# A change to a kernel

A Trainium2 kernel in Tile for eight cores. Each change is traced through the code before it is run; then its result is given, and at the end why.

## The inputs

From the reference program:

~~~python
D_MODEL = 1024
BATCH = 1
SEQ = 256
DEPTH = 2
HEAD_DIM = 64
N_HEADS_A = 8
N_HEADS_B = 8
N_HEADS = N_HEADS_A + N_HEADS_B
ROPE_THETA = 10000.0
DILATED_PATTERNS = ((128, 1), (512, 4), (2048, 16))
QBLK = 64
GRID_W = 64
NA_ROWS = 8
NA_COLS = 16
POOL_WINDOWS = (2, 4, 8, 16)
N_POOL = len(POOL_WINDOWS)
POOL_CH = D_MODEL // N_POOL
N_EXPERTS = 16
N_EXPERT_GROUPS = 4
EXPERTS_PER_GROUP = N_EXPERTS // N_EXPERT_GROUPS
TOP_K = 2
D_EXPERT = D_MODEL
EBLK = 256
N_EVEN = (DEPTH + 1) // 2
N_ODD = DEPTH // 2
DEEPNORM_ALPHA = (2.0 * DEPTH) ** 0.25
DEEPNORM_BETA = (8.0 * DEPTH) ** -0.25
LN_EPS = 1e-5
NEG_INF = -1e30
kernel_name = 'hybrid_dilated_neighbourhood_pool_moe_encoder'
_drawn_inputs = setup_float32
def setup_float32(seed: int = 0) -> dict:
    key = jax.random.key(0)
    ks = jax.random.split(key, 13)
    d = D_MODEL
    x = jax.random.normal(ks[0], (BATCH, SEQ, d), jnp.float32)
    w_in = jax.random.normal(ks[1], (N_EVEN, d, 3 * d), jnp.float32) * d ** -0.5
    w_out = jax.random.normal(ks[2], (N_EVEN, d, d), jnp.float32) * (d ** -0.5 * DEEPNORM_BETA)
    rpb = jax.random.normal(ks[3], (N_EVEN, N_HEADS_B, 2 * NA_ROWS - 1, 2 * NA_COLS - 1), jnp.float32) * 0.1
    pool_w = jax.random.normal(ks[4], (N_ODD, N_POOL, POOL_CH, POOL_CH), jnp.float32) * (POOL_CH ** -0.5 * DEEPNORM_BETA)
    pool_scale = 1.0 + 0.1 * jax.random.normal(ks[5], (N_ODD, d), jnp.float32)
    router_w = jax.random.normal(ks[6], (d, N_EXPERTS), jnp.float32) * d ** -0.5
    router_bias = 0.01 * jax.random.normal(ks[7], (N_EXPERTS,), jnp.float32)
    moe_w1 = jax.random.normal(ks[8], (DEPTH, N_EXPERTS, d, D_EXPERT), jnp.float32) * d ** -0.5
    moe_w3 = jax.random.normal(ks[9], (DEPTH, N_EXPERTS, d, D_EXPERT), jnp.float32) * d ** -0.5
    moe_w2 = jax.random.normal(ks[10], (DEPTH, N_EXPERTS, D_EXPERT, d), jnp.float32) * (D_EXPERT ** -0.5 * DEEPNORM_BETA)
    ln_g = 1.0 + 0.05 * jax.random.normal(ks[11], (DEPTH, 2, d), jnp.float32)
    ln_b = 0.02 * jax.random.normal(ks[12], (DEPTH, 2, d), jnp.float32)
    return {'x': x, 'w_in': w_in, 'w_out': w_out, 'rpb': rpb, 'pool_w': pool_w,
            'pool_scale': pool_scale, 'router_w': router_w, 'router_bias': router_bias,
            'moe_w1': moe_w1, 'moe_w3': moe_w3, 'moe_w2': moe_w2, 'ln_g': ln_g, 'ln_b': ln_b}
def setup_float32(seed=0):
    import zlib
    import numpy as np
    out = dict(_drawn_inputs(seed))
    spreads = {}
    factors = {'rpb': 3.012}
    for name, (base, spread) in spreads.items():
        noise = np.random.default_rng([zlib.crc32(name.encode()), seed]).standard_normal(out[name].shape)
        drawn = base * np.exp(spread * noise) if base else spread * noise
        out[name] = __import__('jax').numpy.asarray(drawn.astype(out[name].dtype))
    for name, factor in factors.items():
        out[name] = (out[name] * factor).astype(out[name].dtype)
    return out
def setup_inputs():
    return {k: jnp.asarray(v).astype(jnp.bfloat16) for k, v in setup_float32(0).items()}
~~~

## The kernel

This version passes the check below.

~~~python
import numpy as np
import ml_dtypes
import concourse.bass as bass
from concourse import mybir
BF = mybir.dt.bfloat16
F32 = mybir.dt.float32
ACT = mybir.ActivationFunctionType
ALU = mybir.AluOpType
AX = mybir.AxisListType
ALPHA = float((2.0 * 2) ** 0.25)
EPS = 1e-5 / (ALPHA * ALPHA)
NEG = -1e30
CAP = 64
RING = 56
WR = 18
def input_shard_spec():
    m = ("core_a", "core_b", "hbm")
    return {
        "rpb": (None, m, None, None),
        "moe_w1": (None, m, None, None),
        "moe_w3": (None, m, None, None),
        "moe_w2": (None, m, None, None),
    }
def _bf(a):
    return np.ascontiguousarray(np.asarray(a, np.float32).astype(ml_dtypes.bfloat16))
def _tables():
    t = {}
    t["ident"] = _bf(np.eye(128))
    flip = np.zeros((128, 128), np.float32)
    for b in range(2):
        for i in range(64):
            flip[b * 64 + i, b * 64 + 63 - i] = 1.0
    tri = (np.arange(128)[:, None] <= np.arange(128)[None, :]).astype(np.float32)
    ones = np.ones((128, 128), np.float32)
    mean = np.full((128, 128), 1.0 / 1024, np.float32)
    iota = np.broadcast_to(np.arange(1, CAP + 1, dtype=np.float32), (128, CAP))
    p = np.arange(128)[:, None]
    d = np.abs(np.arange(384)[None, :] - 128 - p)
    cnt = (d <= 64).astype(int) + (d % 4 == 0) + (d % 16 == 0)
    lc = np.where(cnt > 0, np.log(np.maximum(cnt, 1)), NEG).astype(np.float32)
    hi = lc.astype(ml_dtypes.bfloat16).astype(np.float32)
    lo = np.where(cnt > 0, lc - hi, 0.0)
    qc = np.arange(128)[:, None] % 64
    kc = np.arange(64)[None, :]
    cs = np.clip(qc - 8, 0, 48)
    mb = np.where((kc >= cs) & (kc < cs + 16), 0.0, NEG)
    t["early"] = _bf(np.concatenate([flip, mb, hi, lo], axis=1))
    t["late"] = _bf(np.concatenate([tri, ones, mean, iota], axis=1))
    pos = np.arange(256, dtype=np.float32)
    inv = (10000.0 ** (-np.arange(0, 64, 2, dtype=np.float32) / 64)).astype(np.float32)
    ang = (inv[:, None] * pos[None, :]).astype(np.float32)
    c, s = np.cos(ang), np.sin(ang)
    t["rope"] = np.ascontiguousarray(
        np.concatenate([np.concatenate([c, c], 0), np.concatenate([-s, s], 0)], 1).astype(np.float32))
    sel = np.zeros((8, 128, 2, 48), np.float32)
    pa = np.zeros((8, 48, 4, 32), np.float32)
    for core in range(8):
        for pp in range(128):
            for tt in range(2):
                j = 32 * (pp // 16) + 16 * tt + pp % 16 - (32 * core - 8)
                if 0 <= j < 48:
                    sel[core, pp, tt, j] = 1.0
        for g, w in enumerate((2, 4, 8, 16)):
            for i in range(32):
                tok = 32 * core + i
                lo_, hi_ = max(tok - w // 2, 0), min(tok + w // 2, 256)
                for k in range(lo_, hi_):
                    pa[core, k - (32 * core - 8), g, i] += 1.0 / (hi_ - lo_)
                pa[core, i + 8, g, i] -= 1.0
    t["sel"] = _bf(sel.reshape(8, 128, 96))
    t["pa"] = _bf(pa.reshape(8, 48, 128))
    return t
def kernel(tc, ins, outs):
    nc = tc.nc
    out = outs[0]
    tabs = {k: nc.inline_tensor(v, name="c_" + k) for k, v in _tables().items()}
    groups = [list(range(8))]
    with tc.sbuf_pool(name="sb", bufs=1) as sb, tc.sbuf_pool(name="ring", bufs=RING) as ring, \
            tc.psum_pool(name="pf", bufs=6) as pf, tc.psum_pool(name="pt", bufs=2) as pt:
        def S(shape, dt, name):
            return sb.tile(shape, dt, name=name)
        def bank():
            return pf.tile([128, 512], F32, name="b")
        def tbank():
            return pt.tile([128, 1024], BF, name="t")
        ident = S([128, 128], BF, "ident")
        xnat = S([128, 2, 1024], BF, "xnat")
        win = S([128, 3, 8, 2, 64], BF, "win")
        early = S([128, 128 + 64 + 768], BF, "early")
        late = S([128, 448], BF, "late")
        rope = S([64, 2, 256], F32, "rope")
        rpbt = S([128, 2, 4, 64], BF, "rpbt")
        wout = S([128, 1024], BF, "wout")
        xown = S([32, 1024], BF, "xown")
        selt = S([128, 2, 48], BF, "selt")
        pat = S([48, 4, 32], BF, "pat")
        prow = S([8, 1024], BF, "prow")
        rw = S([128, 8, 16], BF, "rw")
        rb = S([32, 16], BF, "rb")
        pscale = S([1, 1024], BF, "pscale")
        pw = S([128, 4, 2, 256], BF, "pw")
        flip, mb = early[:, 0:128], early[:, 128:192]
        mhi, mlo = early[:, 192:576], early[:, 576:960]
        tri, ones, mean_m, iota = late[:, 0:128], late[:, 128:256], late[:, 256:384], late[:, 384:448]
        x = ins["x"][0]
        nc.scalar.dma_start(out=ident[:], in_=tabs["ident"][:])
        for t in range(2):
            nc.sync.dma_start(out=xnat[:, t, :], in_=x[128 * t:128 * t + 128, :])
        nc.scalar.dma_start(out=rope[:].rearrange("p a b -> p (a b)"), in_=tabs["rope"][:])
        nc.scalar.dma_start(out=early[:], in_=tabs["early"][:])
        tc.keep_in_program_order(nc.scalar.preload_act_table_set("natural_log_exp_and_others"))
        pid = nc.sync.partition_id()
        wv = ins["w_in"][0].rearrange("(db p) (th ab h e) -> th p db ab h e", p=128, th=3, ab=2, h=8)
        def load_win(th):
            for ab in range(2):
                nc.sync.dma_start(out=win[:, th, :, ab, :],
                                  in_=wv[th][:, :, ab, bass.ds(pid, 1), :].rearrange("p db h e -> p db (h e)"))
        load_win(0)
        load_win(1)
        rp = ins["rpb"][:]
        for qr in range(4):
            src = bass.AP(tensor=rp.tensor, offset=(7 - qr) * 31 - 48, ap=[[1, 64], [31, 4], [1, 64]])
            nc.sync.dma_start(out=rpbt[64 * (qr % 2):64 * (qr % 2) + 64, qr // 2, :, :], in_=src)
        load_win(2)
        for ab in range(2):
            nc.sync.dma_start(out=wout[64 * ab:64 * ab + 64, :],
                              in_=ins["w_out"][0][512 * ab:512 * ab + 512, :]
                              .rearrange("(h e) d -> h e d", h=8)[bass.ds(pid, 1), :, :].rearrange("h e d -> (h e) d"))
        def load_mid():
            nc.sync.dma_start(out=xown[:], in_=x.rearrange("(r q) d -> r q d", r=8)[bass.ds(pid, 1), :, :]
                              .rearrange("r q d -> (r q) d"))
            nc.sync.dma_start(out=late[:], in_=tabs["late"][:])
            nc.sync.dma_start(out=prow[0:4, :], in_=ins["ln_g"][:].rearrange("a b d -> (a b) d"))
            nc.sync.dma_start(out=prow[4:8, :], in_=ins["ln_b"][:].rearrange("a b d -> (a b) d"))
            nc.sync.dma_start(out=pscale[:], in_=ins["pool_scale"][:])
            nc.sync.dma_start(out=rw[:], in_=ins["router_w"][:].rearrange("(a p) e -> p a e", p=128))
            rbs = ins["router_bias"][:]
            nc.sync.dma_start(out=rb[:], in_=bass.AP(tensor=rbs.tensor, offset=0, ap=[[0, 32], [1, 16]]))
        def load_late():
            nc.sync.dma_start(out=selt[:].rearrange("p a b -> p (a b)"),
                              in_=tabs["sel"][bass.ds(pid, 1), :, :].rearrange("o p f -> (o p) f"))
            nc.sync.dma_start(out=pat[:].rearrange("p a b -> p (a b)"),
                              in_=tabs["pa"][bass.ds(pid, 1), :, :].rearrange("o p f -> (o p) f"))
            nc.sync.dma_start(out=pw[:], in_=ins["pool_w"][0].rearrange("g (cc p) e -> p g cc e", p=128))
        order = []
        for layer in range(2):
            for e in range(2):
                for nm in ("moe_w1", "moe_w3"):
                    for db in range(8):
                        order.append((layer, nm, e, db, 0))
            for half in range(2):
                for kk in range(4):
                    for e in range(2):
                        order.append((layer, "moe_w2", e, kk, half))
        pieces = {}
        state = {"n": 0, "hist": []}
        def feed(k):
            while state["n"] < min(k, len(order)):
                key = order[state["n"]]
                layer, nm, e, a, half = key
                t = ring.tile([128, 1024], BF, name="w")
                w = ins[nm][layer, e]
                if nm == "moe_w2":
                    i = nc.sync.dma_start(
                        out=t[:].rearrange("p (k f) -> p k f", k=2),
                        in_=w[256 * a:256 * a + 256, 512 * half:512 * half + 512].rearrange("(k p) f -> p k f", p=128))
                else:
                    i = nc.sync.dma_start(out=t[:], in_=w[128 * a:128 * a + 128, :])
                h = state["hist"]
                if len(h) >= 4:
                    tc.add_manual_dep(i.ins if hasattr(i, "ins") and hasattr(i.ins, "name") else i, h[-4].name,
                                      mybir.DependencyInfo(mybir.DependencyClass.Sync, mybir.DependencyReason.DATA),
                                      reason="meter the weight stream")
                h.append(i.ins if hasattr(i, "ins") and hasattr(i.ins, "name") else i)
                pieces[key] = t
                state["n"] += 1
        feed(4)
        load_mid()
        feed(48)
        load_late()
        feed(RING)
        send = [S([128, 272, 4], BF, f"send{h}") for h in range(2)]
        recv = [[S([128, 8, 4 * w], BF, f"recv{i}{h}") for h in range(2)] for i, w in enumerate((32, 48, 32))]
        xtok = [S([128, 2, 1024], BF, f"xtok{i}") for i in range(2)]
        gsb = [S([128, 2, 2], F32, f"gsb{i}") for i in range(2)]
        fin = [S([128, 1024], BF, f"fin{t}") for t in range(2)]
        eps = S([128, 1], F32, "eps")
        nc.vector.memset(eps[:], EPS)
        for h in range(2):
            nc.gpsimd.memset(send[h][:], 0.0)
        shared = [b[:] for b in sum(recv, []) + xtok + gsb + fin]
        with tc.collective(replica_groups=groups, shared_outs=shared, sems=12) as cc:
            sems = list(cc.sems)
            def a2a(step, h, win_tok):
                b = send[h][:]
                off = 0 if win_tok == 48 else 32
                src = bass.AP(tensor=b.tensor, offset=b.offset + off, ap=[list(b.ap[0]), [128, 8], [1, win_tok * 4]])
                dst, sem = recv[step][h], sems[2 * step + h]
                n = cc.remote_dma_broadcast_einops(dst[:], src, remote_sem=sem, rearrange="R p S f -> S p R f")
                cc.wait_inc(sem, n, acquire=[dst[:]])
            def warm(k):
                ps = bank()
                for _ in range(k):
                    tc.keep_in_program_order(nc.tensor.matmul(ps[:, 0:256], lhsT=ident[:], rhs=xnat[:, 0, 0:256],
                                                              start=True, stop=True))
            xT = S([128, 8, 256], BF, "xT")
            for t in range(2):
                ps = tbank()
                for db in range(8):
                    nc.tensor.transpose(ps[:, db * 128:db * 128 + 128], xnat[:, t, db * 128:db * 128 + 128], ident[:])
                eng = nc.vector.tensor_copy if t == 0 else nc.scalar.copy
                eng(xT[:, :, t * 128:t * 128 + 128], ps[:].rearrange("p (a b) -> p a b", a=8))
            qk = S([128, 2, 256], BF, "qk")
            t1, t2 = S([64, 256], F32, "t1"), S([64, 256], F32, "t2")
            for th in range(2):
                psq, psr = bank(), bank()
                for db in range(8):
                    nc.tensor.matmul(psq[:, 0:256], lhsT=win[:, th, db, :, :].rearrange("p a e -> p (a e)"),
                                     rhs=xT[:, db, :], start=db == 0, stop=db == 7)
                for db in range(8):
                    for hf in range(2):
                        nc.tensor.matmul(psr[32 * hf:32 * hf + 32, 0:256],
                                         lhsT=win[:, th, db, 0, 32 - 32 * hf:64 - 32 * hf], rhs=xT[:, db, :],
                                         start=db == 0, stop=db == 7)
                sc = 0.125 if th == 0 else 1.0
                nc.scalar.activation(qk[64:128, th, :], psq[64:128, 0:256], ACT.Copy, scale=sc)
                nc.vector.scalar_tensor_tensor(t1[:], psq[0:64, 0:256], sc, rope[:, 0, :], op0=ALU.mult, op1=ALU.mult)
                nc.vector.scalar_tensor_tensor(t2[:], psr[0:64, 0:256], sc, rope[:, 1, :], op0=ALU.mult, op1=ALU.mult)
                nc.vector.tensor_tensor(qk[0:64, th, :], t1[:], t2[:], op=ALU.add)
            pss, mx, sm = {}, {}, {}
            for hd in (1, 0):
                for t in range(2):
                    pss[hd, t] = bank()
                    o = pss[hd, t][:, 0:256]
                    base = 64 * hd
                    nc.tensor.matmul(o, lhsT=qk[base:base + 64, 0, t * 128:t * 128 + 128],
                                     rhs=qk[base:base + 64, 1, :], start=True, stop=False)
                    if hd == 0:
                        off = 128 - 128 * t
                        nc.tensor.matmul(o, lhsT=ident[:], rhs=mhi[:, off:off + 256], start=False, stop=False)
                        nc.tensor.matmul(o, lhsT=ident[:], rhs=mlo[:, off:off + 256], start=False, stop=True)
                    else:
                        nc.tensor.matmul(o, lhsT=flip, rhs=rpbt[:, t, :, :].rearrange("p a b -> p (a b)"),
                                         start=False, stop=False)
                        mbb = bass.AP(tensor=mb.tensor, offset=mb.offset, ap=[list(mb.ap[0]), [0, 4], [1, 64]])
                        nc.tensor.matmul(o, lhsT=ident[:], rhs=mbb, start=False, stop=True)
            vsb = S([128, 2, 128], BF, "vsb")
            psv = bank()
            for t in range(2):
                for db in range(8):
                    nc.tensor.matmul(psv[:, t * 128:t * 128 + 128], lhsT=xT[:, db, t * 128:t * 128 + 128],
                                     rhs=win[:, 2, db, :, :].rearrange("p a e -> p (a e)"), start=db == 0, stop=db == 7)
            pr = {}
            for hd in (1, 0):
                for t in range(2):
                    m, a_ = S([128, 1], F32, f"mx{hd}{t}"), S([128, 1], F32, f"sm{hd}{t}")
                    p_ = S([128, 256], BF, f"pr{hd}{t}")
                    nc.vector.tensor_reduce(m[:], pss[hd, t][:, 0:256], axis=AX.X, op=ALU.max, negate=True)
                    nc.scalar.activation(p_[:], pss[hd, t][:, 0:256], ACT.Exp, bias=m[:], scale=1.0, accum_out=a_[:])
                    sm[hd, t], pr[hd, t] = a_, p_
            nc.scalar.copy(vsb[:].rearrange("p a b -> p (a b)"), psv[:, 0:256])
            pso = bank()
            for hd in (1, 0):
                ptp = tbank()
                for t in range(2):
                    nc.vector.reciprocal(sm[hd, t][:], sm[hd, t][:])
                    nc.vector.tensor_scalar(pr[hd, t][:], pr[hd, t][:], sm[hd, t][:], None, op0=ALU.mult)
                    for kt in range(2):
                        nc.tensor.transpose(ptp[:, kt * 256 + t * 128:kt * 256 + t * 128 + 128],
                                            pr[hd, t][:, kt * 128:kt * 128 + 128], ident[:])
                pT = S([128, 2, 256], BF, f"pT{hd}")
                nc.vector.tensor_copy(pT[:].rearrange("p a b -> p (a b)"), ptp[:, 0:512])
                for kt in range(2):
                    nc.tensor.matmul(pso[64 * hd:64 * hd + 64, 0:256], lhsT=vsb[:, kt, 64 * hd:64 * hd + 64],
                                     rhs=pT[:, kt, :], start=kt == 0, stop=kt == 1)
            osb = S([128, 256], BF, "osb")
            nc.vector.tensor_copy(osb[:], pso[:, 0:256])
            def evac_send(ps, db0, scale, eng):
                j = db0 % 4
                dst = send[db0 // 4][:, 8:264, j:j + 2].rearrange("p t d -> p d t")
                src = ps[:].rearrange("p (d t) -> p d t", d=2)
                if eng == 0:
                    nc.vector.tensor_scalar(dst, src, scale, None, op0=ALU.mult)
                else:
                    nc.scalar.activation(dst, src, ACT.Copy, scale=scale)
            for dp in range(4):
                ps = bank()
                for k in range(2):
                    nc.tensor.matmul(ps[:, k * 256:k * 256 + 256],
                                     lhsT=wout[:, (2 * dp + k) * 128:(2 * dp + k) * 128 + 128], rhs=osb[:],
                                     start=True, stop=True)
                evac_send(ps, 2 * dp, 1.0 / ALPHA, dp % 2)
                if dp == 1:
                    a2a(0, 0, 32)
            warm(10)
            a2a(0, 1, 32)
            pps = tbank()
            for db in range(8):
                nc.tensor.transpose(pps[:, db * 8:db * 8 + 8], prow[:, db * 128:db * 128 + 128], ident[0:8, 0:8])
            prm = S([128, 8, 8], F32, "prm")
            nc.vector.tensor_copy(prm[:], pps[:, 0:64].rearrange("p (b r) -> p r b", r=8))
            def bc(row, n):
                a = prm[:, row, :]
                return bass.AP(tensor=a.tensor, offset=a.offset, ap=[list(a.ap[0]), [4, 2], [0, n], [1, 4]])
            def layer_norm(z, n, row, tag, warm1, warm2):
                zz = [S([128, 2, 48, 4], BF, f"zz{h}")[:, :, 0:n, :] for h in range(2)]
                nc.vector.tensor_copy(zz[0][:, 0, :, :], z[0])
                nc.scalar.activation(zz[1][:, 1, :, :], z[1], ACT.Square)
                nc.scalar.activation(zz[0][:, 1, :, :], z[0], ACT.Square)
                nc.vector.tensor_copy(zz[1][:, 0, :, :], z[1])
                warm(warm1)
                ps = bank()
                st = ps[:, 0:2 * n].rearrange("p (a n) -> p a n", a=2)
                for db in range(8):
                    nc.tensor.matmul(st, lhsT=mean_m, rhs=zz[db // 4][:, :, :, db % 4], start=db == 0, stop=db == 7)
                mu, m2 = S([128, 48], F32, "mu")[:, 0:n], S([128, 48], F32, "m2")[:, 0:n]
                zm = S([128, 2, 48, 4], F32, "zm")[:, :, 0:n, :]
                def bt(a, halves):
                    ap = [list(a.ap[0]), [1, n], [0, 4]]
                    return bass.AP(tensor=a.tensor, offset=a.offset, ap=ap[:1] + [[0, 2]] * halves + ap[1:])
                nc.scalar.activation(m2[:], st[:, 0, :], ACT.Square)
                nc.vector.tensor_copy(mu[:], st[:, 0, :])
                nc.vector.tensor_tensor(m2[:], st[:, 1, :], m2[:], op=ALU.subtract)
                nc.vector.tensor_scalar(m2[:], m2[:], 0.0, None, op0=ALU.max)
                nc.scalar.activation(m2[:], m2[:], ACT.Ln, bias=eps[:])
                nc.scalar.activation(m2[:], m2[:], ACT.Exp, scale=-0.5)
                for h in range(2):
                    nc.vector.tensor_tensor(zm[:, h, :, :], z[h], bt(mu[:], 0), op=ALU.subtract)
                nc.vector.tensor_tensor(zm[:], zm[:], bc(row, n), op=ALU.mult)
                nc.vector.tensor_tensor(zm[:], zm[:], bt(m2[:], 1), op=ALU.mult)
                xo = S([128, 2, n, 4], BF, "xo" + tag)
                nc.vector.tensor_tensor(xo[:], zm[:], bc(4 + row, n), op=ALU.add)
                warm(warm2)
                return xo
            def zbanks(n):
                return [bank()[:, 0:4 * n].rearrange("p (n d) -> p n d", d=4) for _ in range(2)]
            def rs_sum(z, step, n):
                for h in range(2):
                    for r in range(8):
                        nc.tensor.matmul(z[h].rearrange("p n d -> p (n d)"), lhsT=ident[:], rhs=recv[step][h][:, r, :],
                                         start=False, stop=r == 7, skip_group_check=True)
            def token_major(xo, n, split):
                ps = [tbank(), tbank()]
                o = S([48, 1024], BF, "tm")[0:n, :]
                for db in range(8):
                    nc.tensor.transpose(ps[db // 4][0:n, (db % 4) * 128:(db % 4) * 128 + 128],
                                        xo[:, db // 4, :, db % 4], ident[:])
                nc.scalar.copy(o[:, 0:512], ps[0][0:n, 0:512])
                (nc.vector.tensor_copy if split else nc.scalar.copy)(o[:, 512:1024], ps[1][0:n, 0:512])
                return o
            def allgather(sem, mine, dst):
                return sum(cc.remote_dma_broadcast_einops(dst[t], mine[16 * t:16 * t + 16, :], remote_sem=sem,
                                                          repeat="R p f -> S (R p) f") for t in range(2))
            def router(xo, layer):
                tag = ""
                ps = bank()
                for db in range(8):
                    nc.tensor.matmul(ps[0:32, 0:16], lhsT=xo[:, db // 4, :, db % 4], rhs=rw[:, db, :], start=db == 0, stop=db == 7)
                aff, sel = S([32, 16], F32, "aff" + tag), S([32, 16], F32, "sel" + tag)
                nc.scalar.activation(aff[:], ps[0:32, 0:16], ACT.Exp, scale=-1.0)
                tm = token_major(xo, 32, False)
                warm(WR)
                tc.keep_in_program_order(nc.scalar.preload_act_table_set("silu_and_others"))
                nc.vector.tensor_scalar(aff[:], aff[:], 1e30, 1.0, op0=ALU.min, op1=ALU.add)
                nc.vector.reciprocal(aff[:], aff[:])
                ext = S([32, 4, 2, 4], F32, "ext")
                def rep2(a):
                    return bass.AP(tensor=a.tensor, offset=a.offset, ap=[list(a.ap[0]), [4, 4], [0, 2], [1, 4]])
                nc.vector.tensor_tensor(ext[:], rep2(aff[:]), rep2(rb[:]), op=ALU.add)
                e = ext[:]
                lo = bass.AP(tensor=e.tensor, offset=e.offset, ap=[list(e.ap[0]), [8, 4], [0, 2], [1, 4]])
                hi = bass.AP(tensor=e.tensor, offset=e.offset + 1, ap=[list(e.ap[0]), [8, 4], [1, 2], [1, 4]])
                pr8 = S([32, 4, 2, 4], F32, "pr8")
                nc.vector.tensor_tensor(pr8[:], lo, hi, op=ALU.add)
                gs, gm = S([32, 4], F32, "gs" + tag), S([32, 1], F32, "gm" + tag)
                nc.vector.tensor_reduce(gs[:], pr8[:], axis=AX.XY, op=ALU.max)
                nc.vector.tensor_reduce(gm[:], gs[:], axis=AX.X, op=ALU.max)
                nc.vector.tensor_scalar(gs[:], gs[:], gm[:], -1e4, op0=ALU.is_lt, op1=ALU.mult)
                g = gs[:]
                gb = bass.AP(tensor=g.tensor, offset=g.offset, ap=[list(g.ap[0]), [1, 4], [0, 4]])
                nc.vector.tensor_tensor(sel[:].rearrange("p (g e) -> p g e", g=4), ext[:, :, 0, :], gb, op=ALU.add)
                m8 = S([32, 8], F32, "m8" + tag)
                nc.vector.max(m8[:], sel[:])
                gate, gsum = S([32, 16], F32, "gate" + tag), S([32, 1], F32, "gsum" + tag)
                nc.vector.scalar_tensor_tensor(gate[:], sel[:], m8[:, 1:2], aff[:], op0=ALU.is_ge, op1=ALU.mult,
                                               accum_out=gsum[:])
                nc.vector.reciprocal(gsum[:], gsum[:])
                nc.vector.tensor_scalar(gate[:], gate[:], gsum[:], 1.0 / ALPHA, op0=ALU.mult, op1=ALU.mult)
                n2 = 0
                for t in range(2):
                    n2 += cc.remote_dma_broadcast_einops(gsb[layer][:, t, :], gate[16 * t:16 * t + 16, :],
                                                         remote_sem=sems[6 + layer], rearrange="R p (S e) -> S (R p) e")
                xn = allgather(sems[8 + layer], tm, [xtok[layer][:, t, :] for t in range(2)])
                cc.wait_inc(sems[6 + layer], n2, acquire=[gsb[layer][:]])
                cc.wait_inc(sems[8 + layer], xn, acquire=[xtok[layer][:]])
            def moe(layer):
                tag = ""
                g, xt = gsb[layer], xtok[layer]
                msk = S([128, 2, 2], BF, "msk" + tag)
                nc.vector.tensor_scalar(msk[:], g[:], 0.0, None, op0=ALU.is_gt)
                ps = bank()
                nc.tensor.matmul(ps[:, 2:4], lhsT=tri, rhs=msk[:, 0, :], start=True, stop=True)
                nc.tensor.matmul(ps[:, 4:6], lhsT=tri, rhs=msk[:, 1, :], start=True, stop=False)
                nc.tensor.matmul(ps[:, 4:6], lhsT=ones, rhs=msk[:, 0, :], start=False, stop=True)
                pos = S([128, 4], F32, "pos" + tag)
                nc.vector.tensor_tensor(pos[:], ps[:, 2:6], msk[:].rearrange("p t e -> p (t e)"), op=ALU.mult)
                G, GG = S([128, 4, CAP], BF, "G" + tag), S([128, 4, CAP], BF, "GG" + tag)
                def b64(a):
                    return bass.AP(tensor=a.tensor, offset=a.offset, ap=[list(a.ap[0]), [1, 4], [0, CAP]])
                io = bass.AP(tensor=iota.tensor, offset=iota.offset, ap=[list(iota.ap[0]), [0, 4], [1, CAP]])
                nc.vector.tensor_tensor(G[:], io, b64(pos[:]), op=ALU.is_equal)
                nc.vector.tensor_tensor(GG[:], G[:], b64(g[:].rearrange("p t e -> p (t e)")), op=ALU.mult)
                xe = S([128, 8, 128], BF, "xe" + tag)
                for hb in range(2):
                    ps = bank()
                    for k in range(4):
                        db = hb * 4 + k
                        for t in range(2):
                            nc.tensor.matmul(ps[:, k * 128:k * 128 + 128], lhsT=xt[:, t, db * 128:db * 128 + 128],
                                             rhs=G[:, 2 * t:2 * t + 2, :].rearrange("p e s -> p (e s)"),
                                             start=t == 0, stop=t == 1)
                    if hb == 0:
                        nc.vector.tensor_copy(xe[:, 0:4, :].rearrange("p a b -> p (a b)"), ps[:])
                    else:
                        nc.scalar.copy(xe[:, 4:8, :].rearrange("p a b -> p (a b)"), ps[:])
                stp = tbank()
                for t in range(2):
                    nc.tensor.transpose(stp[:, t * 128:t * 128 + 128],
                                        GG[:, 2 * t:2 * t + 2, :].rearrange("p e s -> p (e s)"), ident[:])
                sT = S([128, 8, 2, 16], BF, "sT" + tag)
                nc.vector.tensor_copy(sT[:].rearrange("p r t q -> p t r q"),
                                      stp[:, 0:256].rearrange("p (t r q) -> p t r q", t=2, r=8))
                if layer == 0:
                    scale_pool()
                hts = []
                for e in range(2):
                    banks = []
                    for nm in ("moe_w1", "moe_w3"):
                        ps = bank()
                        for db in range(8):
                            w = pieces[(layer, nm, e, db, 0)]
                            for hb in range(8):
                                nc.tensor.matmul(ps[:, hb * 64:hb * 64 + 64], lhsT=w[:, hb * 128:hb * 128 + 128],
                                                 rhs=xe[:, db, e * 64:e * 64 + 64], start=db == 0 and hb == 0,
                                                 stop=db == 7, skip_group_check=True)
                            if layer == 0:
                                feed(RING + order.index((layer, nm, e, db, 0)) + 1)
                        banks.append(ps)
                    sl, hT = S([128, 512], F32, "sl"), S([128, 8, 64], BF, f"hT{e}" + tag)
                    nc.scalar.activation(sl[:], banks[0][:], ACT.Silu)
                    nc.vector.tensor_tensor(hT[:].rearrange("p a b -> p (a b)"), sl[:], banks[1][:], op=ALU.mult)
                    hts.append(hT)
                tc.keep_in_program_order(nc.scalar.preload_act_table_set("natural_log_exp_and_others"))
                y = S([128, 1024], BF, "y")
                for half in range(2):
                    ps = bank()
                    for kk in range(4):
                        for k in range(2):
                            for e in range(2):
                                w = pieces[(layer, "moe_w2", e, kk, half)]
                                kb = 2 * kk + k
                                nc.tensor.matmul(ps[64 * e:64 * e + 64, :], lhsT=hts[e][:, kb, :],
                                                 rhs=w[:, k * 512:k * 512 + 512], start=kb == 0, stop=kb == 7,
                                                 skip_group_check=True)
                        if layer == 0:
                            feed(RING + order.index((layer, "moe_w2", 1, kk, half)) + 1)
                    nc.vector.tensor_copy(y[:, half * 512:half * 512 + 256], ps[:, 0:256])
                    nc.scalar.copy(y[:, half * 512 + 256:half * 512 + 512], ps[:, 256:512])
                    for dp in range(2):
                        ps = bank()
                        for k in range(2):
                            db = half * 4 + dp * 2 + k
                            nc.tensor.matmul(ps[:, k * 256:k * 256 + 256], lhsT=y[:, db * 128:db * 128 + 128],
                                             rhs=sT[:].rearrange("p r t q -> p (r t q)"), start=True, stop=True)
                        evac_send(ps, half * 4 + dp * 2, 1.0, dp)
                    if half == 1:
                        warm(10)
                    a2a(1 + layer, half, 48 if layer == 0 else 32)
            def scale_pool():
                psc = [bank(), bank()]
                scr = S([128, 1024], BF, "scr")
                for k in range(2):
                    nc.tensor.matmul(psc[k][:], lhsT=ones[0:1, :], rhs=pscale[:, 512 * k:512 * k + 512], start=True, stop=True)
                    nc.scalar.activation(scr[:, 512 * k:512 * k + 512], psc[k][:], ACT.Copy, scale=1.0 / ALPHA)
                for c in range(2):
                    nc.gpsimd.tensor_tensor(pw[:, :, c, :], pw[:, :, c, :], scr[:].rearrange("p (g e) -> p g e", g=4), op=ALU.mult)
            z = zbanks(32)
            for db in range(8):
                nc.tensor.matmul(z[db // 4][:, :, db % 4], lhsT=xown[:, db * 128:db * 128 + 128], rhs=ident[0:32, 0:32],
                                 start=db % 4 == 0, stop=False, skip_group_check=True)
            rs_sum(z, 0, 32)
            xo = layer_norm(z, 32, 0, "a", 3, 13)
            router(xo, 0)
            moe(0)
            z = zbanks(48)
            for db in range(8):
                for t in range(2):
                    nc.tensor.matmul(z[db // 4][:, :, db % 4], lhsT=xtok[0][:, t, db * 128:db * 128 + 128],
                                     rhs=selt[:, t, :], start=db % 4 == 0 and t == 0, stop=False, skip_group_check=True)
            rs_sum(z, 1, 48)
            x1 = layer_norm(z, 48, 1, "b", 3, 14)
            xw = S([48, 4, 256], BF, "xw")
            for gp in range(2):
                ps = bank()
                for k in range(2):
                    g = 2 * gp + k
                    for c in range(2):
                        nc.tensor.matmul(ps[0:48, k * 256:k * 256 + 256], lhsT=x1[:, gp, :, 2 * k + c], rhs=pw[:, g, c, :],
                                         start=c == 0, stop=c == 1)
                (nc.vector.tensor_copy if gp else nc.scalar.copy)(
                    xw[:, 2 * gp:2 * gp + 2, :].rearrange("p a b -> p (a b)"), ps[0:48, :])
            z = zbanks(32)
            for h in range(2):
                nc.tensor.matmul(z[h].rearrange("p n d -> p (n d)"), lhsT=ident[:],
                                 rhs=x1[:, h, 8:40, :].rearrange("p n d -> p (n d)"), start=True, stop=False,
                                 skip_group_check=True)
                for j in range(4):
                    db = 4 * h + j
                    nc.tensor.matmul(z[h][:, :, j], lhsT=xw[:, db // 2, (db % 2) * 128:(db % 2) * 128 + 128],
                                     rhs=pat[:, db // 2, :], start=False, stop=j == 3, skip_group_check=True)
            x2 = layer_norm(z, 32, 2, "c", 1, 13)
            router(x2, 1)
            moe(1)
            z = zbanks(32)
            for h in range(2):
                nc.tensor.matmul(z[h].rearrange("p n d -> p (n d)"), lhsT=ident[:], rhs=x2[:, h, :, :].rearrange("p n d -> p (n d)"),
                                 start=True, stop=False, skip_group_check=True)
            rs_sum(z, 2, 32)
            xf = layer_norm(z, 32, 3, "d", 2, 13)
            tm = token_major(xf, 32, True)
            ns = [cc.remote_dma_broadcast_einops(fin[t][:], tm[16 * t:16 * t + 16, :], remote_sem=sems[10 + t],
                                                 repeat="R p f -> S (R p) f") for t in range(2)]
            for t in range(2):
                cc.wait_inc(sems[10 + t], ns[t], acquire=[fin[t][:]])
                nc.sync.dma_start(out=out[0].rearrange("(r t q) d -> t r q d", r=8, t=2)[t], in_=fin[t][:])
~~~

## The check

Each version is built for the chip and then run in the instruction-level simulator with its race detector on. The run must end, and the outputs must be finite and agree with the reference within bounds. A version can fail by a data race, a semaphore race, a deadlock, NaN or inf, wrong values, a read of memory that it has not written, or a refusal by the build. The simulator fills memory that was never written with NaN and refuses most reads of bytes that still belong to an earlier tile. Tile gives a tile its slot at its first write; tiles of one tag take their slots in the order in which the code first writes them, while other ready work may be reordered; a deadlock over slots is found when the kernel is built.

## Change 1, to the kernel above

~~~diff
--- before.py
+++ after.py
@@ -11,7 +11,8 @@
 EPS = 1e-5 / (ALPHA * ALPHA)
 NEG = -1e30
 CAP = 64
-RING = 56
+RING = 52
+ENG = mybir.EngineType
 WR = 18
 def input_shard_spec():
     m = ("core_a", "core_b", "hbm")
@@ -76,6 +77,7 @@
     tabs = {k: nc.inline_tensor(v, name="c_" + k) for k, v in _tables().items()}
     groups = [list(range(8))]
     with tc.sbuf_pool(name="sb", bufs=1) as sb, tc.sbuf_pool(name="ring", bufs=RING) as ring, \
+            tc.sbuf_pool(name="spill", bufs=2) as spill, \
             tc.psum_pool(name="pf", bufs=6) as pf, tc.psum_pool(name="pt", bufs=2) as pt:
         def S(shape, dt, name):
             return sb.tile(shape, dt, name=name)
@@ -154,18 +156,19 @@
                         order.append((layer, "moe_w2", e, kk, half))
         pieces = {}
         state = {"n": 0, "hist": []}
+        def load_piece(eng, t, key):
+            layer, nm, e, a, half = key
+            w = ins[nm][layer, e]
+            if nm == "moe_w2":
+                return eng.dma_start(
+                    out=t[:].rearrange("p (k f) -> p k f", k=2),
+                    in_=w[256 * a:256 * a + 256, 512 * half:512 * half + 512].rearrange("(k p) f -> p k f", p=128))
+            return eng.dma_start(out=t[:], in_=w[128 * a:128 * a + 128, :])
         def feed(k):
             while state["n"] < min(k, len(order)):
                 key = order[state["n"]]
-                layer, nm, e, a, half = key
                 t = ring.tile([128, 1024], BF, name="w")
-                w = ins[nm][layer, e]
-                if nm == "moe_w2":
-                    i = nc.sync.dma_start(
-                        out=t[:].rearrange("p (k f) -> p k f", k=2),
-                        in_=w[256 * a:256 * a + 256, 512 * half:512 * half + 512].rearrange("(k p) f -> p k f", p=128))
-                else:
-                    i = nc.sync.dma_start(out=t[:], in_=w[128 * a:128 * a + 128, :])
+                i = load_piece(nc.sync, t, key)
                 h = state["hist"]
                 if len(h) >= 4:
                     tc.add_manual_dep(i.ins if hasattr(i, "ins") and hasattr(i.ins, "name") else i, h[-4].name,
@@ -393,86 +396,125 @@
                 xn = allgather(sems[8 + layer], tm, [xtok[layer][:, t, :] for t in range(2)])
                 cc.wait_inc(sems[6 + layer], n2, acquire=[gsb[layer][:]])
                 cc.wait_inc(sems[8 + layer], xn, acquire=[xtok[layer][:]])
-            def moe(layer):
-                tag = ""
-                g, xt = gsb[layer], xtok[layer]
-                msk = S([128, 2, 2], BF, "msk" + tag)
-                nc.vector.tensor_scalar(msk[:], g[:], 0.0, None, op0=ALU.is_gt)
-                ps = bank()
-                nc.tensor.matmul(ps[:, 2:4], lhsT=tri, rhs=msk[:, 0, :], start=True, stop=True)
-                nc.tensor.matmul(ps[:, 4:6], lhsT=tri, rhs=msk[:, 1, :], start=True, stop=False)
-                nc.tensor.matmul(ps[:, 4:6], lhsT=ones, rhs=msk[:, 0, :], start=False, stop=True)
-                pos = S([128, 4], F32, "pos" + tag)
-                nc.vector.tensor_tensor(pos[:], ps[:, 2:6], msk[:].rearrange("p t e -> p (t e)"), op=ALU.mult)
-                G, GG = S([128, 4, CAP], BF, "G" + tag), S([128, 4, CAP], BF, "GG" + tag)
-                def b64(a):
-                    return bass.AP(tensor=a.tensor, offset=a.offset, ap=[list(a.ap[0]), [1, 4], [0, CAP]])
-                io = bass.AP(tensor=iota.tensor, offset=iota.offset, ap=[list(iota.ap[0]), [0, 4], [1, CAP]])
+            io = bass.AP(tensor=iota.tensor, offset=iota.offset, ap=[list(iota.ap[0]), [0, 4], [1, CAP]])
+            def b64(a):
+                return bass.AP(tensor=a.tensor, offset=a.offset, ap=[list(a.ap[0]), [1, 4], [0, CAP]])
+            def dispatch(pos, g, xt):
+                G, GG = S([128, 4, CAP], BF, "G"), S([128, 4, CAP], BF, "GG")
                 nc.vector.tensor_tensor(G[:], io, b64(pos[:]), op=ALU.is_equal)
                 nc.vector.tensor_tensor(GG[:], G[:], b64(g[:].rearrange("p t e -> p (t e)")), op=ALU.mult)
-                xe = S([128, 8, 128], BF, "xe" + tag)
+                xe = S([128, 8, 2 * CAP], BF, "xe")
                 for hb in range(2):
                     ps = bank()
                     for k in range(4):
                         db = hb * 4 + k
                         for t in range(2):
-                            nc.tensor.matmul(ps[:, k * 128:k * 128 + 128], lhsT=xt[:, t, db * 128:db * 128 + 128],
+                            nc.tensor.matmul(ps[:, k * 2 * CAP:(k + 1) * 2 * CAP], lhsT=xt[:, t, db * 128:db * 128 + 128],
                                              rhs=G[:, 2 * t:2 * t + 2, :].rearrange("p e s -> p (e s)"),
                                              start=t == 0, stop=t == 1)
-                    if hb == 0:
-                        nc.vector.tensor_copy(xe[:, 0:4, :].rearrange("p a b -> p (a b)"), ps[:])
-                    else:
-                        nc.scalar.copy(xe[:, 4:8, :].rearrange("p a b -> p (a b)"), ps[:])
+                    (nc.scalar.copy if hb else nc.vector.tensor_copy)(
+                        xe[:, 4 * hb:4 * hb + 4, :].rearrange("p a b -> p (a b)"), ps[:, 0:8 * CAP])
                 stp = tbank()
                 for t in range(2):
-                    nc.tensor.transpose(stp[:, t * 128:t * 128 + 128],
+                    nc.tensor.transpose(stp[0:2 * CAP, t * 128:t * 128 + 128],
                                         GG[:, 2 * t:2 * t + 2, :].rearrange("p e s -> p (e s)"), ident[:])
-                sT = S([128, 8, 2, 16], BF, "sT" + tag)
+                sT = S([2 * CAP, 8, 2, 16], BF, "sT")
                 nc.vector.tensor_copy(sT[:].rearrange("p r t q -> p t r q"),
-                                      stp[:, 0:256].rearrange("p (t r q) -> p t r q", t=2, r=8))
-                if layer == 0:
-                    scale_pool()
+                                      stp[0:2 * CAP, 0:256].rearrange("p (t r q) -> p t r q", t=2, r=8))
+                return xe, sT
+            def piece(layer, fetch, nm, e, a, half):
+                if not fetch:
+                    return pieces[(layer, nm, e, a, half)]
+                t = spill.tile([128, 1024], BF, name="wf")
+                load_piece(nc.scalar, t, (layer, nm, e, a, half))
+                return t
+            def experts(layer, xe, fetch):
                 hts = []
                 for e in range(2):
                     banks = []
                     for nm in ("moe_w1", "moe_w3"):
                         ps = bank()
                         for db in range(8):
-                            w = pieces[(layer, nm, e, db, 0)]
+                            w = piece(layer, fetch, nm, e, db, 0)
                             for hb in range(8):
-                                nc.tensor.matmul(ps[:, hb * 64:hb * 64 + 64], lhsT=w[:, hb * 128:hb * 128 + 128],
-                                                 rhs=xe[:, db, e * 64:e * 64 + 64], start=db == 0 and hb == 0,
+                                nc.tensor.matmul(ps[:, hb * CAP:(hb + 1) * CAP], lhsT=w[:, hb * 128:hb * 128 + 128],
+                                                 rhs=xe[:, db, e * CAP:(e + 1) * CAP], start=db == 0 and hb == 0,
                                                  stop=db == 7, skip_group_check=True)
-                            if layer == 0:
+                            if layer == 0 and not fetch:
                                 feed(RING + order.index((layer, nm, e, db, 0)) + 1)
                         banks.append(ps)
-                    sl, hT = S([128, 512], F32, "sl"), S([128, 8, 64], BF, f"hT{e}" + tag)
-                    nc.scalar.activation(sl[:], banks[0][:], ACT.Silu)
-                    nc.vector.tensor_tensor(hT[:].rearrange("p a b -> p (a b)"), sl[:], banks[1][:], op=ALU.mult)
+                    sl, hT = S([128, 512], F32, "sl")[:, 0:8 * CAP], S([128, 8, CAP], BF, f"hT{e}")
+                    nc.scalar.activation(sl, banks[0][:, 0:8 * CAP], ACT.Silu)
+                    nc.vector.tensor_tensor(hT[:].rearrange("p a b -> p (a b)"), sl, banks[1][:, 0:8 * CAP], op=ALU.mult)
                     hts.append(hT)
+                return hts
+            def down(layer, hts, half, fetch):
+                ps = bank()
+                for kk in range(4):
+                    ws = [piece(layer, fetch, "moe_w2", e, kk, half) for e in range(2)]
+                    for k in range(2):
+                        for e in range(2):
+                            kb = 2 * kk + k
+                            nc.tensor.matmul(ps[CAP * e:CAP * e + CAP, :], lhsT=hts[e][:, kb, :],
+                                             rhs=ws[e][:, k * 512:k * 512 + 512], start=kb == 0, stop=kb == 7,
+                                             skip_group_check=True)
+                    if layer == 0 and not fetch:
+                        feed(RING + order.index((layer, "moe_w2", 1, kk, half)) + 1)
+                y = S([2 * CAP, 512], BF, f"y{half}")
+                nc.vector.tensor_copy(y[:, 0:256], ps[0:2 * CAP, 0:256])
+                nc.scalar.copy(y[:, 256:512], ps[0:2 * CAP, 256:512])
+                return y
+            def scatter(ps, y, sT, dp, start):
+                for k in range(2):
+                    db = dp * 2 + k
+                    nc.tensor.matmul(ps[:, k * 256:k * 256 + 256], lhsT=y[:, db * 128:db * 128 + 128],
+                                     rhs=sT[:].rearrange("p r t q -> p (r t q)"), start=start and k == 0, stop=True,
+                                     skip_group_check=True)
+            def overflow(layer, pos, g, xt, over):
+                with tc.For_i(0, 256 // CAP - 1):
+                    nc.vector.tensor_scalar(pos[:], pos[:], float(CAP), None, op0=ALU.subtract)
+                    xe, sT = dispatch(pos, g, xt)
+                    hts = experts(layer, xe, True)
+                    for half in range(2):
+                        y = down(layer, hts, half, True)
+                        for dp in range(2):
+                            ps = bank()
+                            scatter(ps, y, sT, dp, True)
+                            o = over[:, half * 4 + dp * 2:half * 4 + dp * 2 + 2, :].rearrange("p a b -> p (a b)")
+                            nc.vector.tensor_tensor(o, ps[:], o, op=ALU.add)
+            def moe(layer):
+                g, xt = gsb[layer], xtok[layer]
+                msk = S([128, 2, 2], BF, "msk")
+                nc.vector.tensor_scalar(msk[:], g[:], 0.0, None, op0=ALU.is_gt)
+                ps = bank()
+                nc.tensor.matmul(ps[:, 2:4], lhsT=tri, rhs=msk[:, 0, :], start=True, stop=True)
+                nc.tensor.matmul(ps[:, 4:6], lhsT=tri, rhs=msk[:, 1, :], start=True, stop=False)
+                nc.tensor.matmul(ps[:, 4:6], lhsT=ones, rhs=msk[:, 0, :], start=False, stop=True)
+                for t in range(2):
+                    nc.tensor.matmul(ps[:, 6:8], lhsT=ones, rhs=msk[:, t, :], start=t == 0, stop=t == 1)
+                pos, cnt = S([128, 4], F32, "pos"), S([1, 1], mybir.dt.int32, "cnt")
+                nc.vector.tensor_tensor(pos[:], ps[:, 2:6], msk[:].rearrange("p t e -> p (t e)"), op=ALU.mult)
+                nc.vector.tensor_reduce(cnt[:], ps[0:1, 6:8], axis=AX.X, op=ALU.max)
+                over = S([128, 8, 256], BF, "over")
+                nc.gpsimd.memset(over[:], 0.0)
+                xe, sT = dispatch(pos, g, xt)
+                count = nc.values_load(cnt[0:1, 0:1], engines=(ENG.PE, ENG.DVE, ENG.Activation), min_val=0, max_val=256)
+                with tc.If(count > CAP, preferred_fallthrough_block=False):
+                    overflow(layer, pos, g, xt, over)
+                if layer == 0:
+                    scale_pool()
+                hts = experts(layer, xe, False)
                 tc.keep_in_program_order(nc.scalar.preload_act_table_set("natural_log_exp_and_others"))
-                y = S([128, 1024], BF, "y")
                 for half in range(2):
-                    ps = bank()
-                    for kk in range(4):
-                        for k in range(2):
-                            for e in range(2):
-                                w = pieces[(layer, "moe_w2", e, kk, half)]
-                                kb = 2 * kk + k
-                                nc.tensor.matmul(ps[64 * e:64 * e + 64, :], lhsT=hts[e][:, kb, :],
-                                                 rhs=w[:, k * 512:k * 512 + 512], start=kb == 0, stop=kb == 7,
-                                                 skip_group_check=True)
-                        if layer == 0:
-                            feed(RING + order.index((layer, "moe_w2", 1, kk, half)) + 1)
-                    nc.vector.tensor_copy(y[:, half * 512:half * 512 + 256], ps[:, 0:256])
-                    nc.scalar.copy(y[:, half * 512 + 256:half * 512 + 512], ps[:, 256:512])
+                    sc = [bank(), bank()]
                     for dp in range(2):
-                        ps = bank()
-                        for k in range(2):
-                            db = half * 4 + dp * 2 + k
-                            nc.tensor.matmul(ps[:, k * 256:k * 256 + 256], lhsT=y[:, db * 128:db * 128 + 128],
-                                             rhs=sT[:].rearrange("p r t q -> p (r t q)"), start=True, stop=True)
-                        evac_send(ps, half * 4 + dp * 2, 1.0, dp)
+                        db = half * 4 + dp * 2
+                        nc.tensor.matmul(sc[dp][:], lhsT=ident[:], rhs=over[:, db:db + 2, :].rearrange("p a b -> p (a b)"),
+                                         start=True, stop=False, skip_group_check=True)
+                    y = down(layer, hts, half, False)
+                    for dp in range(2):
+                        scatter(sc[dp], y, sT, dp, False)
+                        evac_send(sc[dp], half * 4 + dp * 2, 1.0, dp)
                     if half == 1:
                         warm(10)
                     a2a(1 + layer, half, 48 if layer == 0 else 32)
~~~

### Trace

1. The diff, in order.
 - Constants: `RING = 56` becomes `RING = 52`; `ENG` is added.
 - Pools: `spill` with `bufs=2` is added.
 - `load_piece(eng, t, key)` takes over the body of the load in `feed`.
 - `dispatch` makes tags `G`, `GG`, `xe`, `sT` with the old shapes at CAP 64.
 - `piece` returns a ring tile, or loads a `wf` tile on the scalar queue.
 - `experts`, `down`, `scatter` are split out of `moe`; tags `sl`, `hT0`, `hT1`, `y0`, `y1`.
 - `overflow` is a `tc.For_i(0, 3)` body with its own `dispatch`, `experts`, `down`, `scatter`, adding into `over`.
 - `moe`: count matmuls into `ps[:, 6:8]`, tags `cnt` and `over`, `values_load`, `tc.If(count > CAP)`, then the main experts, and `sc` banks seeded with `over`.

2. Ring of 52. `order` holds 32 + 16 = 48 pieces per layer, 96 in all. `feed(RING)` loads 0..51. After piece 0 is used, `feed(RING + 0 + 1)` loads piece 52 into piece 0's slot. At index 16, `feed(69)` loads up to piece 68, needing piece 16's slot, whose matmuls were just written. In the last w2 group the index is 47, so the target is 100, cut to 96. Layer 1 pieces 48..95 all fit beside what remains. With `fetch` true, `not fetch` keeps `feed` out of the loop. This closes.

3. Space in bytes per partition. Old `sb` tiles, added up tag by tag: weights, tables and inputs 29408; `send` 4352; `recv` 14336; `xtok` 8192; `gsb`, `fin`, `eps` 4192; attention tiles `xT` to `osb` 12544; `prm` to `xo` 6016; `tm` and the router 2624; the MoE tiles 9792 with `y`; `scr` and `xw` 4096. Together this is 95552. The old ring is 56 × 2048 = 114688, total 210240. Now the ring is 106496, `spill` 4096, `over` 8 × 256 × 2 = 4096, `cnt` 32, and `y0` + `y1` equal the old `y`. The total is 210272. The Trainium skill gives about 208 KiB usable. It fits, with about 2,600 bytes over.

4. Count matmuls. `ps[:, 2:4]` is one closed group; `ps[:, 4:6]` starts and accumulates; `ps[:, 6:8]` starts at `t == 0` and accumulates at `t == 1`. The Trainium skill's PSUM page says a start clears the bits of the whole bank, not the data. Each group is complete before the next start, so no sum is lost. `cnt` is a VectorE max over `ps[0:1, 6:8]` into int32 in SBUF; the values are integers at most 256. Legal and written before `values_load`.

5. PSUM seeding. `sc[dp]` gets `ident` × `over` over all 512 columns with `start=True`, then `scatter(..., False)` adds with `start=False` for both `k`. Bits are set by the seed, so the adds accumulate. In `overflow`, `start and k == 0` clears the bank, writes columns 0:256, and `k == 1` finds clear bits and overwrites 256:512. `over` is zeroed by `nc.gpsimd.memset(over[:], 0.0)` before either use. Arithmetic closes. Banks: two `sc` banks plus one for `down` fit in six.

6. Is the window arithmetic of `overflow` right? Trip 1 has `pos` minus 64, so token 65 matches slot 1; trip 2 covers 129..192; trip 3 covers 193..256. Tokens masked out have 0, then -64 and so on, never matching `iota` 1..64. The main `dispatch` builds `G` before the subtraction. Right.

7. Tile slots of the `sb` pool. `S` is `sb.tile(shape, dt, name=name)` in a pool with `bufs=1`, so each name is one tag with one slot. Which tags are taken twice while the first tile is still alive? In `moe`:
 - `xe, sT = dispatch(pos, g, xt)` writes the outer `xe` and `sT`.
 - inside the If, `xe, sT = dispatch(pos, g, xt)` makes new tiles of tags `xe` and `sT`; the Python names are local to `overflow`, so the outer tiles are untouched as objects.
 - after the If, `hts = experts(layer, xe, False)` and `scatter(sc[dp], y, sT, dp, False)` read the outer tiles.
 So the outer tile's last reader stands after the inner tile's first write in the same slot.

8. Can the outer `sT` be let go before the If block? Its readers are the main `scatter` matmuls. They accumulate into `sc[dp]`, after the matmul with `rhs=over[:, db:db + 2, :]` and `start=True` on the same bank. That matmul reads `over`, which the loop writes by `nc.vector.tensor_tensor(o, ps[:], o, op=ALU.add)`. So the chain is: inner `sT` written, inner `scatter`, `over` updated, seed of `sc`, main `scatter`, release of the outer `sT`. The inner `sT` needs that release for its one slot. This is a cycle, and reordering of ready work cannot break it, as every link is a data dependency or the slot itself.

9. The same for `xe`. The inner `xe` waits for the outer `xe`'s release, which follows the main `experts` matmuls. Those write banks of tag `b`, first written after the inner banks of that tag in code order, and the main `hT0` follows the inner `hT0` on its tag. The inner banks and `hT0` follow the inner `xe`. This is a second cycle, through tag order.

10. Does it matter whether the branch is taken? The count may stay at or below 64 in every run, but the slots are assigned when the kernel is built, and the If body is traced and scheduled as one block in any case. Both layers have the same pattern, layer 0 first.

11. The other repeated tags, briefly. `G` and `GG`: the outer tiles are read only in the same `dispatch`, before the If; free in time. `sl`, `hT0`, `hT1`, `y0`, `y1`: the loop's uses end inside the loop, and the main ones are first written later. `wf` with two slots: `down` holds both `ws` tiles at once, and the next pair waits for their matmuls; it closes. `pos` and `over` are single tiles, not retaken inside.

12. The loop under an If: the back edge is an all-engine barrier, while `values_load` names only PE, DVE and Activation. How the builder treats SP and Pool there is not printed, so nothing is rested on it.

13. Weighing. Arithmetic, space, bits and ring feed hold. The certain fault is the one-slot tags `xe` and `sT`, taken again in `overflow` while the outer tiles still have readers behind the If. It exists on every schedule and is met at scheduling, before any value is computed. The forecast is a deadlock over slots, found at the build.

Verdict before the run: it deadlocks (chance of passing: 5 in 100).

### Result

The version deadlocked.

~~~text
concourse.bass_interp.DeadlockException: Deadlock detected!
Tile over_1831 (needed by I-1832, InstMemset from kernel.py::499) is waiting for a slot of tag 'over' (without tag= or offset=, a tile's tag is its name) of pool 'sb' (bufs=1); all of that tag's slots are held by over_646.
Tile xe_708 (needed by I-690, BassTileConditionalBlock from kernel.py::502) is waiting for a slot of tag 'xe' (without tag= or offset=, a tile's tag is its name) of pool 'sb' (bufs=1); all of that tag's slots are held by xe_652.
Tile w_1172 (needed by I-1173, InstDMACopy from kernel.py::166) is waiting for a slot of tag 'w' (without tag= or offset=, a tile's tag is its name) of pool 'ring' (bufs=52); all of that tag's slots are held by w_145, w_147, w_149, w_151, w_160, w_162, w_164, w_166, w_168, w_170, w_172, w_174, w_176, w_178, w_180, w_182, w_184, w_186, w_188, w_190, w_192, w_194, w_196, w_198, w_200, w_202, w_204, w_206, w_208, w_210, w_212, w_214, w_216, w_218, w_220, w_222, w_224, w_226, w_228, w_230, w_232, w_234, w_236, w_238, w_240, w_242, w_244, w_246, w_251, w_253, w_255, w_257.
If the tiles on a line above must be live at the same time, raise bufs= for their tag or give some of them another tag.
Core 0, ins I-1157, InstMatmult from kernel.py::525 deadlocked waiting for instruction I-1151, InstMatmult from kernel.py::470 to start in instruction I-1157
Core 0, ins I-1158, InstActivation from kernel.py::526 deadlocked waiting for instruction I-1157, InstMatmult from kernel.py::525 to complete in instruction I-1158
Core 0, ins I-1158, InstActivation from kernel.py::526 deadlocked waiting for instruction I-1151, InstMatmult from kernel.py::470 to start in instruction I-1158
Core 0, ins I-1159, InstMatmult from kernel.py::525 deadlocked waiting for instruction I-1157, InstMatmult from kernel.py::525 to start in instruction I-1159
[cut]
~~~

## Trying a fix

Steps 7 to 9 found this fault: xe_708 is the inner tile the conditional block needs, and xe_652 is the main one; the over and w lines follow. The main `dispatch` must come after the If, as spare tags would nearly fill SBUF; `pos` must survive, so `overflow` needs a copy.

~~~diff
--- before.py
+++ after.py
@@ -498,8 +498,10 @@
                 over = S([128, 8, 256], BF, "over")
                 nc.gpsimd.memset(over[:], 0.0)
-                xe, sT = dispatch(pos, g, xt)
+                left = S([128, 4], F32, "left")
+                nc.vector.tensor_copy(left[:], pos[:])
                 count = nc.values_load(cnt[0:1, 0:1], engines=(ENG.PE, ENG.DVE, ENG.Activation), min_val=0, max_val=256)
                 with tc.If(count > CAP, preferred_fallthrough_block=False):
-                    overflow(layer, pos, g, xt, over)
+                    overflow(layer, left, g, xt, over)
+                xe, sT = dispatch(pos, g, xt)
                 if layer == 0:
                     scale_pool()
~~~

The loop's `xe` and `sT` end inside the If, before the main tiles are first written, so one slot serves both. The main `dispatch` still reads the unshifted `pos`, while the loop subtracts from `left`. The copy adds 32 bytes to the total of step 3, leaving about 2,500. The remaining risk is a second fault in the loop under the If, whose barrier concerns engines that `values_load` does not name; the failed build could have hidden it. Chance of passing: 70 in 100.

The patched version was refused by the build.

~~~text
ValueError: tc.If if_I-662: instruction I-4970 in arm block tile_context_88_test_kernel_if_I-662_false executes on engine SP, but the condition value is only available on Activation, DVE, PE — engines without the condition value skip the If's arms entirely, so this work would never execute and anything synchronizing with it would deadlock at the join. Make the condition value available on SP (e.g. values_load(..., engines=...) or alloc_registers(..., engines=...) that include it), or move this work out of the If.
~~~

### A second try, on top of the first

The slot deadlock of the first try is gone; the build now refuses a fault that it hid. The message says that I-4970, in the false arm of `if_I-662`, executes on SP, while the condition exists only on Activation, DVE and PE. No line of `overflow` issues work on SP; likely it comes from the `tc.For_i` inside the If, whose back edge is an all-engine barrier and semaphore reset by default, with the other arm made to match. Step 12 left this open. The line that sets it off is `values_load` with `engines=(ENG.PE, ENG.DVE, ENG.Activation)`. A repair that keeps the `tc.For_i` inside the If has to supply the value on every engine the loop holds. Pool takes part in the same barrier and would be missed as SP was, so both are added. Moving the loop out would lose the conditional overflow.

~~~diff
--- before.py
+++ after.py
@@ -500,5 +500,6 @@
                 left = S([128, 4], F32, "left")
                 nc.vector.tensor_copy(left[:], pos[:])
-                count = nc.values_load(cnt[0:1, 0:1], engines=(ENG.PE, ENG.DVE, ENG.Activation), min_val=0, max_val=256)
+                count = nc.values_load(cnt[0:1, 0:1], engines=(ENG.PE, ENG.DVE, ENG.Activation, ENG.SP, ENG.Pool),
+                                       min_val=0, max_val=256)
                 with tc.If(count > CAP, preferred_fallthrough_block=False):
                     overflow(layer, left, g, xt, over)
~~~

With the count on all five engines, each one enters the same arm, so SP and Pool work in either arm runs. The weight loads on SP and the sends on Pool stand before or after the If in program order, and none depends on itself through it. The remaining risks are a further build check on the loop under the If, and an ordering fault between the block and the ring loads or the collective, unseen until now. Chance of passing: 72 in 100.

The patched version passed the check.

The run confirms both patches together, not on a chip. That `pos` keeps the main window follows from the code. The patch cures both faults, but gives up starting the main `dispatch` before the block. "must come after the If" is too strong: by the count, spare tags take 2560 of about 2,600 free bytes. `tc.For_i` as the source of the SP work stays likely.

## Why change 1 failed

The rule, from the code and the check: `S` allocates from a pool with `bufs=1`, so one name is one slot, and a later tile of a tag waits for the last reader of the earlier one. A conditional block is scheduled as one unit, so outer readers that depend on its result or on its tags cannot come before it.

The second rule, from the refusal in the first try: engines without the condition value skip the arms of an If, so every engine with work in an arm needs the value.

In the kernel before the change there was no If, and each layer made one `xe` and one `sT`, read to the end before layer 1 took them again.

On a chip. The build stops while the instructions are being ordered, so no program exists and nothing reaches a chip.

The trace in hindsight. The forecast of a slot deadlock was right, and steps 7 to 9 decided it. The message names the `xe` wait; the `sT` cycle of step 8 follows from the code, but the printed part does not name it.

Step 9's "The inner banks and `hT0` follow the inner `xe`" holds because the If body is scheduled as one unit. By data alone the first inner `dispatch` bank would be filled before `xe`, which is copied out of it, while the banks of the inner `experts` would still follow `xe`.

The space sum of step 3 recounts to 210272 bytes of about 208 KiB, about 2,600 left, and the ring indices of step 2 (69, 47, 100) also recount.

Step 12 left the engines of the loop open. The refusal in the first try shows that an arm of this If holds work on SP, which needs the condition value: a second fault stood behind the deadlock.

To carry over. When a helper that allocates named tiles from a `bufs=1` pool is called again inside a conditional block, check whether the first call's tiles still have readers after the block, and whether those readers depend on what the block writes or on tags that it takes first. Then check that each engine with work in either arm, loop bookkeeping included, has the condition value.
